# A change to a kernel

A Trainium2 kernel in Tile. Each change is traced through the code before it is run; then its result is given, and at the end why.

## The inputs

From the reference program:

~~~python
D_MODEL = 1024
BATCH = 1
SEQ = 1024
DEPTH = 1
CHUNK = 64
P_DIM = 256
SB_HEAD_DIM = 64
SB_WIDTH = 3 * D_MODEL // 8
SB_HEADS = SB_WIDTH // SB_HEAD_DIM
SB_QBLOCK = 128
ML_HEADS = 4
ML_WIDTH = 3 * D_MODEL // 8
ML_HEAD_DIM = ML_WIDTH // ML_HEADS
CONV_K = 4
SGU_WIDTH = D_MODEL - SB_WIDTH - ML_WIDTH
SGU_GROUPS = 4
SGU_GROUP_DIM = SGU_WIDTH // SGU_GROUPS
SGU_BLOCK = 128
IN_SPLITS = (SB_WIDTH, SB_WIDTH, SB_WIDTH, ML_WIDTH, ML_WIDTH, ML_WIDTH, ML_WIDTH, ML_HEADS, ML_HEADS, SGU_WIDTH, SGU_WIDTH)
N_IN = 3 * SB_WIDTH + 4 * ML_WIDTH + 2 * ML_HEADS + 2 * SGU_WIDTH
N_GROUPS = 4
EXPERTS_PER_GROUP = 8
N_EXPERTS = N_GROUPS * EXPERTS_PER_GROUP
TOP_K = 2
D_EXPERT = D_MODEL // 4
MOE_BLOCK = 512
EPS = 1e-6
kernel_name = "hymba_style_sb_mlstm_gmlp_hmoe_ple"
F32 = jnp.float32
~~~

The reference program's inputs, by name, type and shape:

~~~text
x: float32 [1, 1024, 1024]
p: float32 [1, 1, 1024, 256]
norm1_g: float32 [1, 1024]
w_in: float32 [1, 1024, 3208]
conv_w: float32 [1, 4, 768]
conv_b: float32 [1, 768]
igate_b: float32 [1, 4]
fgate_b: float32 [1, 4]
mnorm_g: float32 [1, 384]
sb_out_g: float32 [1, 384]
sgu_ln_g: float32 [1, 256]
sgu_ln_b: float32 [1, 256]
sgu_w: float32 [1, 4, 128, 128]
sgu_b: float32 [1, 4, 128]
sgu_out_g: float32 [1, 256]
w_out: float32 [1, 1024, 1024]
norm2_g: float32 [1, 1024]
router_gw: float32 [1, 1024, 4]
router_gb: float32 [1, 4]
router_ew: float32 [1, 1024, 32]
router_eb: float32 [1, 32]
w_gate: float32 [1, 32, 1024, 256]
w_up: float32 [1, 32, 1024, 256]
w_down: float32 [1, 32, 256, 1024]
ple_norm_g: float32 [1, 1024]
ple_gate_w: float32 [1, 1024, 1024]
ple_proj_w: float32 [1, 256, 1024]
final_g: float32 [1024]
~~~

## The kernel

This version passes the check below. Parts that the changes do not touch are left out, as marked.

~~~python
import math
from contextlib import ExitStack
import concourse.bass as bass
import concourse.tile as tile
from concourse import mybir
from concourse.bass import ds
from concourse.masks import make_identity
from concourse._compat import with_exitstack
F32 = mybir.dt.float32
F16 = mybir.dt.float16
I32 = mybir.dt.int32
AF = mybir.ActivationFunctionType
OP = mybir.AluOpType
# ... lines 14 to 16 left out
P = 128
S = 1024
D = 1024
NT = S // P
KT = D // P
EPS = 1e-6
SW = 64.0
ISW = 1.0 / SW
# ... lines 25 to 27 left out
HM = 4
DM = 96
WM = HM * DM
WU = 256
NG = 4
CQA, CKA, CVA = 0, 384, 768
CQB, CKB, CVB, COB = 1152, 1536, 1920, 2304
CUC = 2696
NE = 32
EPG = 8
DE = 256
CAP = 128
BIG = 1 << 20
ZCLAMP = 40.0
NB = WM + 8
# ... lines 43 to 49 stand in the diff
@with_exitstack
def hybrid_kernel(ctx, tc, x, p, norm1_g, w_in, conv_w, conv_b, igate_b, fgate_b, mnorm_g, sb_out_g,
                  sgu_ln_g, sgu_ln_b, sgu_w, sgu_b, sgu_out_g, w_out, norm2_g,
                  router_gw, router_gb, router_ew, router_eb, w_gate, w_up, w_down,
                  ple_norm_g, ple_gate_w, ple_proj_w, final_g, out, dbg=None, stop=99):
    nc = tc.nc
    dbg = dbg or {}
    def pool(c, name, bufs=1, side="left", space=None):
        kw = {"space": space} if space is not None else {"side": side, "reuse_waits": "tile"}
        return c.enter_context(tc.tile_pool(name=name, bufs=bufs, **kw))
    const = pool(ctx, "const")
    dram = pool(ctx, "dram", space=DRAM)
    ps = pool(ctx, "ps", 1, space=PSUM)
    small = pool(ctx, "small", 4)
    jk = const.tile([P, D], F16, name="jk")
    turn = {}
    def bank(which, name, dt=F32, n=512):
        i = turn.get(which, 0)
        turn[which] = i + 1
        b = which[i % len(which)]
        return ps.tile([P, n], dt, tag="b" + b, name=name)
# ... lines 71 to 73 left out
    def rows(src, n):
        return bass.AP(tensor=src.tensor, offset=src.offset, ap=[[0, P], [1, n]])
# ... lines 76 to 85 left out
    def split(hi, lo, src, scale):
        nc.scalar.activation(hi, src, AF.Copy, scale=scale)
        nc.vector.scalar_tensor_tensor(lo, src, scale, hi, op0=OP.mult, op1=OP.subtract)
    def mm3(o, a, w, first, last):
        nc.tensor.matmul(o, a[0], w[0], start=first, stop=False)
        nc.tensor.matmul(o, a[0], w[1], start=False, stop=False)
        nc.tensor.matmul(o, a[1], w[0], start=False, stop=last)
# ... lines 93 to 97 left out
    identh = const.tile([P, P], F16, name="identh")
    nc.vector.tensor_copy(identh, ident)
    negm = const.tile([P, P], F16, name="negm")
# ... lines 101 to 107 left out
    tri = const.tile([P, P], F16, name="tri")
# ... lines 109 to 111 left out
    ones = const.tile([P, P], F16, name="ones")
# ... lines 113 to 124 left out
    hn2s = dram.tile([S, 2 * D], F16, name="hn2s")
    h2s = dram.tile([S, D], F32, name="h2s")
    pps = dram.tile([S, D], F32, name="pps")
    tab = dram.tile([S * NE, 4], I32, name="tab")
    ys = dram.tile([2 * S, D], F32, name="ys")
    arena = pool(ctx, "arena").tile([P, 36 * S], F16, name="arena")
    def view(off, shape, dt):
        n = math.prod(shape[1:]) * (1 if dt == F16 else 2)
        v = arena[:, off // 2:off // 2 + n]
        if dt != F16:
# ... lines 135 to 140 left out
    class Slots:
        def __init__(self, **tags):
            self.tags, self.n = tags, dict.fromkeys(tags, 0)
        def tile(self, shape, dt, tag, name=None, bufs=None):
            offs = self.tags[tag]
            self.n[tag] += 1
            return view(offs[(self.n[tag] - 1) % len(offs)], shape, dt)
    hTh = view(0, [P, KT, S], F16)
    hTl = view(16384, [P, KT, S], F16)
    wp = Slots(wh=(32768, 39040), wl=(45312, 51584), wst=(57856, 60992, 64128), wst4=(57856, 60992, 64128, 67264), wo=(57856, 61952),
               zr=(67264, 68816, 70368), vn=(70368, 71920),
               Pm=(32768,), kt=(34816,), vw=(36352,), nd=(45312,), ycl=(46864, 47888))
    def awake(n, which="7"):
        pz = bank(which, f"awake{n}")
        for _ in range(n):
            nc.tensor.matmul(pz[:, :P], tri, ones, start=True, stop=True)
    def load_w(name, cols, tag="wst"):
        n = sum(c[1] for c in cols)
        wh = wp.tile([P, KT, NB], F16, "wh")
        wl = wp.tile([P, KT, NB], F16, "wl")
        parts = []
        def fetch():
            k0 = 2 * len(parts)
# ... lines 164 to 171 left out
            parts.append((wh[:, k0:k0 + 2, :n], wl[:, k0:k0 + 2, :n], st[:, :, :n]))
        for _ in wp.tags[tag]:
            fetch()
        return wh, wl, parts, fetch
    def split_w(W):
        def lo(h, l, st):
            nc.vector.scalar_tensor_tensor(l, st, SW, h, op0=OP.mult, op1=OP.subtract)
            W[3]()
        for n in range(KT // 2):
# ... lines 181 to 183 left out
            nc.scalar.activation(h, st, AF.Copy, scale=SW)
            yield
        lo(*W[2][-1])
    def proj(name, m, n, ops, halves=True):
        pz = bank("012", name)
        for k in range(KT):
            a, w = ops(k)
            mm3(pz[:m, :n], a, w, k == 0, k == KT - 1)
# ... lines 192 to 194 left out
    def projT(name, W, c0, m, half):
        sl = slice(half * 512, half * 512 + 512)
        return proj(name, m, 512, lambda k: ([w[:, k, c0:c0 + m] for w in W[:2]], (hTh[:, k, sl], hTl[:, k, sl])))
    def projN(name, W, n, t, halves=True):
        sl = slice(t * P, t * P + P)
# ... lines 200 to 204 left out
    woh = wop.tile([P, KT, D], F16, name="woh")
    wol = wop.tile([P, KT, D], F16, name="wol")
    gy = wop.tile([P, D], F32, name="gy")
# ... lines 208 to 213 left out
    at = pool(cA, "at", 2, "right")
    vp = pool(cA, "vp", 1, "right")
    V = vp.tile([P, NT, HA, 2, DA], F16, name="V")
    def qk_out(QK, qp, kp, half):
        QH, QL, KS = QK
        A, B = slice(0, 64), slice(64, 128)
        sl = slice(half * 512, half * 512 + 512)
        if qp is not None:
            for q, R in ((0, A), (1, B)):
                nc.scalar.activation(QH[R, q, sl], qp[R], AF.Copy, scale=ISW)
            for q, R in ((0, A), (1, B)):
                nc.vector.scalar_tensor_tensor(QL[R, q, sl], qp[R], ISW, QH[R, q, sl], op0=OP.mult, op1=OP.subtract)
# ... lines 226 to 229 left out
        else:
            for q, R in ((0, A), (1, B)):
                nc.scalar.activation(KS[R, q, sl], kp[R], AF.Copy, scale=ISW)
            for q, R, O in ((0, A, B), (1, B, A)):
                nc.vector.scalar_tensor_tensor(KS[O, q, sl], kp[R], ISW, KS[R, q, sl],
                                               op0=OP.mult, op1=OP.subtract)
    def proj_qk(j, W, QK, *halves):
        for half in halves:
            yield projT(f"pq{j}{half}", W, 0, P, half), lambda pz: qk_out(QK, pz, None, half)
            yield projT(f"pk{j}{half}", W, P, P, half), lambda pz: qk_out(QK, None, pz, half)
    def qk_tiles(j):
        if j % 2:
            return [wol[:, 2 * n:2 * n + 2] for n in range(3)]
        return [qkp.tile([P, 2, S], F16, name=f"{n}{j}", tag=n) for n in ("QH", "QL", "KS")]
    QKS = [qk_tiles(0)]
    with ExitStack() as cx:
        xp = pool(cx, "xp", 3, "right")
        g1 = xp.tile([P, D], F32, name="g1", bufs=1)
        vrow = xp.tile([64, P], F32, name="vrow", bufs=1)
        nc.vector.memset(vrow, 0.0)
        xs, rs = {}, {}
        def load(t):
            xs[t] = xp.tile([P, D], F32, name=f"x{t}", tag="x")
            nc.sync.dma_start(xs[t], x[0, t * P:(t + 1) * P, :])
        def root(t):
            rs[t] = rnorm(xs[t], D, f"r1_{t}", "n1")
        def norm(t):
            nc.vector.scalar_tensor_tensor(xs[t], xs[t], rs[t], g1, op0=OP.mult, op1=OP.mult)
        def turned(t):
            sl = slice(t * P, t * P + P)
            pts = []
            for k0 in (0, 4):
                pt = bank("56", f"pt{t}{k0}")
                for k in range(4):
                    nc.tensor.transpose(pt[:, k * P:(k + 1) * P], xs[t][:, (k0 + k) * P:(k0 + k + 1) * P], ident)
                pts.append((k0, pt.rearrange("p (k t) -> p k t", t=P)))
            for k0, pt in pts:
                split(hTh[:, k0:k0 + 4, sl], hTl[:, k0:k0 + 4, sl], pt, 1.0)
# ... lines 268 to 270 left out
        def values_out(t, pz):
            split(V[:, t, :, 0, :], V[:, t, :, 1, :], pz[:, :WA].rearrange("p (h d) -> p h d", d=DA), ISW)
        loads = [(vrow[16:40], conv_w[0].rearrange("j (k c) -> (j k) c", c=P)),
                 (vrow[40:46], conv_b[0].rearrange("(k c) -> k c", c=P)), (vrow[46:50], sgu_b[0]),
                 (gy[:, 0:WA], rows(sb_out_g, WA)), (gy[:, WA:WA + WM], rows(mnorm_g, WM)),
                 (gy[:, WA + WM:], rows(sgu_out_g, WU)),
                 (lgb[:, 0], rows(sgu_ln_g, WU)), (lgb[:, 1], rows(sgu_ln_b, WU))]
        def others_turned():
            pv = bank("56", "pvec")
            nc.tensor.transpose(pv[:, :64], vrow, ident[:64, :64])
            nc.vector.tensor_copy(vec, pv[:, :64])
            pt = bank("56", "psw")
# ... lines 283 to 285 left out
        sw = xp.tile([P, NG, P], F32, name="sw", bufs=1)
        load(0)
        nc.scalar.dma_start(g1, rows(norm1_g, D))
        with tc.manual_schedule(engines=FOUR):
# ... lines 290 to 294 left out
            turned(0)
# ... lines 296 to 302 left out
            for t in range(NT):
# ... lines 304 to 306 left out
                if t + 1 < NT:
                    turned(t + 1)
# ... lines 309 to 338 left out
    def advance(gens=side):
        for g in list(gens):
            if next(g, side) is side:
                gens.remove(g)
    def sgu(i):
# ... lines 344 to 352 left out
        for g in range(NG):
            nc.vector.tensor_scalar(vn[:, g], vt[:, g], mv[:, g, 0:1], r[:, g:g + 1], op0=OP.subtract, op1=OP.mult)
# ... lines 355 to 359 left out
        pm = bank("012", f"pm{i}")
# ... lines 361 to 364 left out
        for g in range(NG):
            gs = slice(g * 64, g * 64 + 64)
# ... lines 367 to 374 left out
    def uv_out(pz, a, t):
        nc.scalar.activation(uv[:, t, a], pz[:, :WU], AF.Copy, scale=ISW)
# ... lines 377 to 384 left out
    def sgu_all():
        live = []
        for n in range(2 * NT + 9):
            if n % 2 == 0 and n < 2 * NT:
                live.append(sgu(n // 2))
            for g in list(live):
                if next(g, side) is side:
# ... lines 392 to 394 left out
    def ob_out(pz, t):
# ... lines 396 to 401 left out
        nc.scalar.activation(zr, zr, AF.Exp, scale=-1.0)
# ... lines 403 to 410 left out
    def vb_out(pz, t):
        zr = wp.tile([P, HM, DM + 1], F32, "zr")
        nc.gpsimd.memset(zr[:, :, DM:], 1.0)
        nc.scalar.activation(zr[:, :, :DM], pz[:, :WM].rearrange("p (h d) -> p h d", h=HM), AF.Copy, scale=ISW)
# ... lines 415 to 421 left out
    def conv_out(pz, jj, half):
# ... lines 423 to 426 left out
        nc.scalar.activation(cx_[:, 3 + half * 512:3 + half * 512 + 512], pz, AF.Copy, scale=ISW)
# ... lines 428 to 430 left out
        ca = ev.tile([P, S], F32, name=f"ca{jj}", tag="ca", bufs=3)
# ... lines 432 to 437 left out
        sg = ev.tile([P, S], F32, name=f"cs{jj}", tag="ca", bufs=3)
# ... lines 439 to 442 left out
        nc.scalar.activation(sg, sg, AF.Exp, scale=-1.0)
# ... lines 444 to 451 left out
    def gate_rows():
# ... lines 453 to 462 left out
        pt = bank("012", "grt")
# ... lines 464 to 474 left out
        nc.vector.scalar_tensor_tensor(lf, lf, 0.0, ga, op0=OP.min, op1=OP.subtract)
# ... lines 476 to 478 left out
        pt = bank("012", "gre")
# ... lines 480 to 482 left out
        be = mi[:, HM + R:2 * R + HM]
# ... lines 484 to 488 left out
        pt = bank("012", "grm")
# ... lines 490 to 493 left out
        nc.vector.tensor_tensor(nm, ga, m0, op=OP.subtract)
        nc.sync.dma_start(mxd, nm)
        nc.vector.tensor_tensor(li, li, ga, op=OP.subtract)
# ... lines 497 to 500 left out
        nc.scalar.activation(e3, m0, AF.Exp, scale=-1.0, bias=gb[:, 2:3])
        yield
        pt = bank("012", "grc")
# ... lines 504 to 508 left out
    def w_out_all():
# ... lines 510 to 513 left out
        live = [fetch(0), fetch(1)]
        for k in range(KT):
            yield
            split(woh[:, k], wol[:, k], live.pop(0), SW)
            if k + 2 < KT:
                live.append(fetch(k + 2))
    class Step:
        def __init__(self, h, i):
            self.h, self.i, self.n = h, i, (i + 1) * P
        def scores(self):
            QH, QL, KS = QKS[self.h // 2]
            h, i, n, q = self.h, self.i, self.n, self.h % 2
            tsl = slice(i * P, i * P + P)
            self.z = []
            for s0 in range(0, n, 512):
                m = min(512, n - s0)
                pz = bank("34", f"z{h}{i}{s0}")
# ... lines 531 to 541 left out
        def softplus(self):
            self.sp = at.tile([P, self.w], F32, name=f"sp{self.h}{self.i}", tag=f"sp{self.w}", bufs=1)
            nc.scalar.activation(self.sp[:, :self.n], self.zc[:, :self.n], AF.Exp)
            nc.scalar.activation(self.sp[:, :self.n], self.sp[:, :self.n], AF.Ln, bias=one1)
        def sums(self):
# ... lines 547 to 549 left out
            nc.gpsimd.tensor_tensor(self.zc[:, :n], self.zc[:, :n], sp, op=OP.subtract)
        def weights(self):
            nc.scalar.activation(self.zc[:, :self.n], self.zc[:, :self.n], AF.Exp)
        def turned(self):
            h, i = self.h, self.i
            self.t = []
            for s0 in range(0, i + 1, 4):
                m = min(4, i + 1 - s0)
                pt = bank("56", f"at{h}{i}{s0}")
                for b in range(m):
                    nc.tensor.transpose(pt[:, b * P:(b + 1) * P], self.zc[:, (s0 + b) * P:(s0 + b + 1) * P], ident)
                self.t.append((m, pt))
        def high(self):
            self.a = []
            for s, (m, pt) in enumerate(self.t):
                ah = at.tile([P, 512], F16, name=f"ah{self.h}{self.i}{s}", tag="ah", bufs=3)
                nc.scalar.activation(ah[:, :m * P], pt[:, :m * P], AF.Copy)
                self.a.append(ah)
        def low(self):
            for s, (m, pt) in enumerate(self.t):
                al = at.tile([P, 512], F16, name=f"al{self.h}{self.i}{s}", tag="al", bufs=3)
                nc.vector.tensor_tensor(al[:, :m * P], pt[:, :m * P], self.a[s][:, :m * P], op=OP.subtract)
                self.a[s] = [(self.a[s][:, b * P:(b + 1) * P], al[:, b * P:(b + 1) * P]) for b in range(m)]
        def values(self):
            self.pa = bank("7", f"av{self.h}{self.i}")[:, :P].rearrange("p (l d) -> p l d", l=2)
# ... lines 575 to 592 left out
    class Rows:
        def __init__(self, c):
            self.c, self.sl, self.early = c, slice(c * P, c * P + P), c < 2
        def tile(self, shape, tag, bufs=1):
            if self.early:
                return wp.tile(shape, F32, tag)
            return m3.tile(shape, F32, name=f"{tag}{self.c}", tag=tag, bufs=bufs)
        def bank(self, which, name):
            return bank("012" if self.early else which, name)
# ... lines 602 to 615 left out
        def load_x(self):
            self.xt = o2.tile([P, D], F32, name=f"xr{self.c}", tag="xr")
            nc.sync.dma_start(self.xt, x[0, self.sl, :])
        def chunk(self):
# ... lines 620 to 626 left out
            self.scale()
# ... lines 628 to 637 left out
        def scores(self):
            c, qk = self.c, self.qk
            pS = self.bank("2", f"pS{c}")
            for h in range(HM):
                nc.tensor.matmul(pS[:, h * P:(h + 1) * P], qk[:, HM + h], qk[:, h], start=True, stop=True)
            if c < NT - 1:
                pk = self.bank("3", f"pkt{c}")
# ... lines 645 to 648 left out
            if c < NT - 1:
                self.kt = self.tile([P, HM * DM], "kt")
                nc.scalar.activation(self.kt, pk[:, :HM * DM], AF.Copy)
                self.vw = self.tile([P, HM, DM + 1], "vw")
                nc.gpsimd.tensor_tensor(self.vw, self.va, bc(COLS[:, 1, c], DM + 1), op=OP.mult)
        def reads(self):
            c = self.c
            pn = self.bank("4", f"pn{c}")
# ... lines 657 to 659 left out
            if c:
                pi = self.bank("5", f"pi{c}")
# ... lines 662 to 678 left out
        def state(self):
# ... lines 680 to 682 left out
            pc = self.bank("3", f"pcs{c}")
# ... lines 684 to 692 left out
        def scale(self):
# ... lines 694 to 700 left out
        def turned(self):
            t = self.c
            self.yT = o2.tile([P, 2, KT, P], F16, name=f"yT{t}", tag="yT")
            pts = []
            for a, y in enumerate((ya[:, t], self.yb)):
                pt = bank("67", f"yt{t}{a}")
                for b in range(3):
                    nc.tensor.transpose(pt[:, b * P:(b + 1) * P], y[:, b * P:(b + 1) * P], ident)
                nc.tensor.transpose(pt[:, 3 * P:], self.yc[:, a * P:(a + 1) * P], ident)
                pts.append(pt.rearrange("p (k t) -> p k t", t=P))
            for a, pt in enumerate(pts):
                split(self.yT[:, 0, 4 * a:4 * a + 4], self.yT[:, 1, 4 * a:4 * a + 4], pt, 1.0)
        def out_mm(self, nh, j0=0, j1=KT):
            ns = slice(nh * 512, nh * 512 + 512)
            if j0 == 0:
                self.po = bank("01", f"po{self.c}{nh}")
            for j, k in list(enumerate(KMAP))[j0:j1]:
                mm3(self.po, (self.yT[:, 0, j], self.yT[:, 1, j]), (woh[:, k, ns], wol[:, k, ns]), j == 0, j == KT - 1)
        def residual(self, nh):
            t = self.c
            if nh == 0:
                self.h2 = o3.tile([P, D], F32, name=f"h2{t}", tag="h2")
            ns = slice(nh * 512, nh * 512 + 512)
            nc.vector.scalar_tensor_tensor(self.h2[:, ns], self.po, ISW, self.xt[:, ns], op0=OP.mult, op1=OP.add)
            if nh:
# ... lines 726 to 728 left out
                self.r = rnorm(self.h2, D, f"ro{t}", "no")
        def normed(self):
            t = self.c
            nc.vector.scalar_tensor_tensor(self.xt, self.h2, self.r, g2, op0=OP.mult, op1=OP.mult)
            self.hl = o2.tile([P, 2, D], F16, name=f"hl{t}", tag="hl")
            nc.scalar.activation(self.hl[:, 0], self.xt, AF.Copy)
            eng = nc.vector if t == NT - 1 else nc.gpsimd
            eng.tensor_tensor(self.hl[:, 1], self.xt, self.hl[:, 0], op=OP.subtract)
            eng = nc.gpsimd if t == NT - 1 else nc.sync
            eng.dma_start(hn2s[self.sl, :], self.hl.rearrange("p a n -> p (a n)"))
        def hidden(self):
            t = self.c
            self.hT = o2.tile([P, 2, KT, P], F16, name=f"h2T{t}", tag="h2T", bufs=1)
            for a in range(2):
                pt = bank("67", f"h2t{t}{a}", F16, 1024)
                for k in range(KT):
                    nc.tensor.transpose(pt[:, k * P:(k + 1) * P], self.hl[:, a, k * P:(k + 1) * P], identh)
                (nc.vector.tensor_copy if a and t < NT - 1 else nc.scalar.copy)(self.hT[:, a], pt.rearrange("p (k t) -> p k t", t=P))
        def logits(self):
            t = self.c
            pr = self.pr = bank("5", f"pr{t}")[:, :72].rearrange("p (a n) -> p a n", a=2)
# ... lines 750 to 753 left out
        def route(self):
# ... lines 755 to 765 left out
            nc.vector.tensor_scalar(gx, gl, gm, None, op0=OP.subtract)
# ... lines 767 to 773 left out
            em = sm(NE, "em")
# ... lines 775 to 781 left out
            nc.vector.tensor_tensor(dx, mx[:, 1:2], mx[:, 0:1], op=OP.subtract)
# ... lines 783 to 785 left out
            self.M = [sm(NE, "M1"), sm(NE, "M2")]
            for k in range(2):
                nc.vector.tensor_scalar(self.M[k], ei, xf[:, k:k + 1], None, op0=OP.is_equal)
            self.Mh = sm(NE, "Mh", F16)
# ... lines 790 to 795 left out
        def slots(self, which="4"):
            t, sm, M = self.c, self.sm, self.M
            pp_ = bank(which, f"ppos{t}")[:, :NE]
# ... lines 799 to 801 left out
            slot = sm(NE, "slot")
            nc.vector.scalar_tensor_tensor(slot, pp_, float(NE), ei, op0=OP.mult, op1=OP.add)
            sf = sm(2, "sf")
            for k in range(2):
                nc.vector.scalar_tensor_tensor(M[k], M[k], 1.0, slot, op0=OP.mult, op1=OP.mult, accum_out=sf[:, k:k + 1])
            si = sm(2, "si", I32)
            for k in range(2):
# ... lines 809 to 812 left out
                for o in sc:
                    tc.declare_no_dep(s_.ins, o.ins, reason="distinct rows")
                sc.append(s_)
    def projections():
# ... lines 817 to 828 left out
        def run(groups, first, name):
            for g, (mms, then) in enumerate(groups):
                for pz in mms:
                    if pz is not None:
# ... lines 833 to 851 left out
    with tc.manual_schedule(engines=FOUR):
# ... lines 853 to 861 left out
        for s in range(NSLOT + 2):
            if state["sgu"] and state["wvb"]:
                if wo is not None:
                    side.append(wo)
                    wo = None
            if m2 is None and state["conv"] == 6 and state["gates"] and state["vb"] > 1:
# ... lines 868 to 874 left out
                DC = m2.tile([DM, NT, HM], F32, name="DC", bufs=1)
                Cst = m2.tile([DM, HM, DM + 1], F32, name="Cst", bufs=1)
# ... lines 877 to 879 left out
            if m2 is not None and s - first in (1, 3):
                side.append(T[(s - first) // 2].chunk())
            for g in fresh:
                if next(g, side) is not side:
# ... lines 884 to 902 left out
            stage(s - 4, "turned")
            stage(s, "scores")
            advance(quick)
            if DEBUG:
                print(s, done, state, m2 is not None, wo is None)
# ... lines 908 to 912 left out
    wst = Slots(wst=(0, 8192, 16384, 24576, 32768))
# ... lines 914 to 919 left out
    g2 = lo.tile([P, D], F32, name="g2")
    wr = lo.tile([P, KT, 2, 36], F16, name="wr")
# ... lines 922 to 924 left out
    nc.gpsimd.dma_start(g2, rows(norm2_g, D))
# ... lines 926 to 928 left out
    split(wr[:, :, 0], wr[:, :, 1], wrs, SW)
    nc.gpsimd.dma_start(rb[:, 0:4], rows(router_gb, 4))
    nc.gpsimd.dma_start(rb[:, 4:36], rows(router_eb, 32))
    fill = view(69632, [P, NE * S // P // 4, 4], I32)
# ... lines 933 to 938 left out
    ei = lo.tile([P, NE], F32, name="ei")
    nc.gpsimd.iota(ei, pattern=[[1, NE]], base=0, channel_multiplier=0, allow_small_or_imprecise_dtypes=True)
# ... lines 941 to 946 left out
    Macc = lo.tile([P, NE], F16, name="Macc")
# ... lines 948 to 950 left out
    class Expert:
        def __init__(self, e, w, wst, g, wx=None, tb=None, xg=None):
            self.e, self.w, self.wst, self.g, self.wx, self.tb, self.xg = e, w, wst, g, wx, tb, xg
            self.st = [None] * 3
        def fetch(self, wst, a, q=nc.sync):
            if a < 2:
                st = wst.tile([P, KT, DE], F32, name=f"gst{self.e}{a}", tag="wst")
            else:
                st = wst.tile([P, 2, D], F32, name=f"dst{self.e}", tag="wst")
            q.dma_start(st, self.w[a].rearrange("(k q) n -> q k n", q=P))
            self.st[a] = st
        def free(self, a, now=True):
            if now and self.e != "o":
                assert parts[len(gone)] == (self.e, a)
                gone.append((self.e, a))
        def split_g(self, a, half=None):
            if a == 0 and not half:
                self.gw = [self.g.tile([P, KT, 2 * DE], F16, name=f"g{p_}{self.e}", tag=f"g{p_}") for p_ in "hl"]
            cs = slice(a * DE, (a + 1) * DE)
            ks = slice(0, KT) if half is None else slice(half * 4, half * 4 + 4)
            split(self.gw[0][:, ks, cs], self.gw[1][:, ks, cs], self.st[a][:, ks], SW)
            self.free(a, half != 0)
        def split_d(self):
            if self.e == "o":
                self.dw = [xg.rearrange("p a k n -> p (a k n)").rearrange("p (k n) -> p k n", k=2) for xg in xgs[:2]]
# ... lines 976 to 982 stand in the diff
            nc.gpsimd.indirect_dma_start(
                out=self.xg.rearrange("p a k n -> p (a k n)"), out_offset=None, in_=hn2s,
# ... lines 985 to 991 stand in the diff
                    nc.tensor.transpose(pt[:, k * P:(k + 1) * P], self.xg[:, a, k], identh)
                (nc.vector.tensor_copy if a else nc.scalar.copy)(self.xT[:, a], pt.rearrange("p (k t) -> p k t", t=P))
        def up(self):
            self.pg = bank("23", f"pg{self.e}")
            for k in range(KT):
                mm3(self.pg, (self.xT[:, 0, k], self.xT[:, 1, k]), (self.gw[0][:, k], self.gw[1][:, k]), k == 0, k == KT - 1)
        def act(self):
            sg_ = self.wx.tile([P, DE], F32, name=f"sgl{self.e}", tag="sgl", bufs=1)
            nc.scalar.activation(sg_, self.pg[:, :DE], AF.Silu, scale=ISW)
            self.hm = self.wx.tile([P, DE], F32, name=f"hm{self.e}", tag="hm")
            nc.vector.scalar_tensor_tensor(self.hm, self.pg[:, DE:], ISW, sg_, op0=OP.mult, op1=OP.mult)
        def hidden(self):
            ph = bank("4", f"ph{self.e}")
            for k in range(2):
                nc.tensor.transpose(ph[:, k * P:(k + 1) * P], self.hm[:, k * P:(k + 1) * P], ident)
            self.hT = self.wx.tile([P, 2, 2, P], F16, name=f"hT{self.e}", tag="hT")
            split(self.hT[:, 0], self.hT[:, 1], ph[:, :2 * P].rearrange("p (k t) -> p k t", t=P), 1.0)
        def down(self):
            self.pd = []
            for nh in range(2):
                ns = slice(nh * 512, nh * 512 + 512)
                pd = bank("56", f"pd{self.e}{nh}")
                for k in range(2):
                    mm3(pd, (self.hT[:, 0, k], self.hT[:, 1, k]), (self.dw[0][:, k, ns], self.dw[1][:, k, ns]),
                        k == 0, k == 1)
                self.pd.append(pd)
        def scaled(self):
            self.yo = self.wx.tile([P, D], F32, name=f"yo{self.e}", tag="yo")
            for nh, pd in enumerate(self.pd):
                nc.scalar.activation(self.yo[:, nh * 512:nh * 512 + 512], pd, AF.Copy, scale=self.tb.bitcast(F32)[:, 2:3])
        def scatter(self):
            s_ = nc.gpsimd.indirect_dma_start(
                out=ys, out_offset=bass.IndirectOffsetOnAxis(ap=self.tb[:, 1:2], axis=0),
                in_=self.yo, in_offset=None, bounds_check=2 * S - 1, oob_is_err=False)
            if self.e != "o":
                for o in ysc:
                    tc.declare_no_dep(s_.ins, o.ins, reason="distinct rows")
                ysc.append(s_)
        def run(self):
            for a in range(3):
                self.fetch(self.wst, a)
                if a < 2:
                    self.split_g(a)
                else:
                    self.split_d()
            self.gather()
            for f in (self.turned, self.up, self.act, self.hidden, self.down, self.scaled, self.scatter):
                f()
    E = [Expert(e, (w_gate[0, e], w_up[0, e], w_down[0, e]), wst, gpool) for e in range(NE)]
    yaf = ya.rearrange("p t n -> p (t n)")
    parts = [(0, 0), (0, 1), (1, 0), (1, 1)]
    for e in range(NE):
        parts += [(e + 2, 0), (e + 2, 1), (e, 2)] if e and e + 2 < NE else [(e, 2)] if e else [(0, 2), (2, 0), (2, 1)]
    gone, used = [], []
    def feed(*pools, q=nc.sync):
        for w in pools:
            e, a = parts[len(used)]
            E[e].fetch(w, a, q)
            used.append(w)
    def refill():
        while len(used) < len(parts) and len(used) - NSLOTS < len(gone):
            feed(used[len(used) - NSLOTS])
    def slot(name):
        w = used[len(used) - NSLOTS]
        assert len(used) - NSLOTS < len(gone)
        used.append(w)
        return w.tile([P, KT, DE], F32, name=name, tag="wst").rearrange("p k n -> p (k n)")
    feed(*[wst] * NWST)
    def at_(c, f, *a):
        if 0 <= c < NT:
            getattr(T[c], f)(*a)
    cnt = const.tile([1, NE], F32, name="cnt")
    mxi = const.tile([1, 1], I32, name="mxi")
    cnti = const.tile([1, NE], I32, name="cnti")
    mxc = const.tile([1, 1], F32, name="mxc")
    zero = const.tile([P, 1], F16, name="zero")
    tabs = const.tile([P, NE, 4], I32, name="tabs")
    def counts():
        pcn = bank("2", "pcn")[:, :NE]
# ... lines 1071 to 1076 left out
        nc.gpsimd.dma_start(tabs, tab[0:P * NE].rearrange("(q e) c -> q e c", e=NE))
    with tc.manual_schedule(engines=FOUR):
        T[0].turned()
        T[2].decay()
        T[2].load_y()
        for s in range(2, NT + 1):
            at_(s - 3, "residual", 1)
            at_(s, "scores")
            at_(s - 1, "turned")
# ... lines 1086 to 1091 left out
            at_(s - 4, "hidden")
            at_(s - 2, "residual", 0)
            at_(s - 2, "out_mm", 1)
            at_(s, "scale")
            for i in HALVES.get(s, ()):
                E[i // 4].split_g(i % 4 // 2, i % 2)
                if i % 2:
                    feed(wst)
# ... lines 1100 to 1111 left out
        T[n - 2].hidden()
# ... lines 1113 to 1116 left out
        T[n - 1].hidden()
# ... lines 1118 to 1122 left out
        T[n].hidden()
        T[n - 1].route()
        nc.gpsimd.dma_start(h2s[T[n].sl, :], T[n].h2)
        T[n].logits()
        T[n - 1].slots("01")
        T[n].route()
        T[n].slots("01")
        counts()
        E[0].split_d()
    cO.close()
    cM.close()
    cR.close()
    fg, g3 = yaf[:, 0:D], yaf[:, D:2 * D]
    ws3 = pool(ctx, "ws3", NWS3)
    feed(*[ws3] * NWS3)
# ... lines 1138 to 1147 stand in the diff
        if 0 <= e < NE:
            getattr(E[e], f)(*a)
    over = nc.values_load(mxi, min_val=0, max_val=S)
    with tc.If(over > CAP):
        with tc.tile_pool(name="ovc", bufs=1, side="right") as ovc:
            with tc.For_i(0, NE) as e:
                with tc.For_i(1, S // CAP) as b:
                    n_e = nc.values_load(cnti[:, ds(e, 1)], min_val=0, max_val=S)
                    with tc.If(n_e > b * CAP):
                        tb = ovc.tile([P, 4], I32, name="tbo")
                        nc.gpsimd.dma_start(tb, tab.rearrange("(b q e) c -> b q e c", q=CAP, e=NE)[ds(b, 1), :, ds(e, 1), :]
                                            .rearrange("b q e c -> q (b e c)"))
                        sq = lambda w: w[0, ds(e, 1)].rearrange("o k n -> (o k) n")
                        Expert("o", (sq(w_gate), sq(w_up), sq(w_down)), ovc, ovc, ovc, tb, xgs[-1]).run()
    wx = pool(c5, "wx", 2, "right")
    for e in range(NE):
        E[e].tb, E[e].xg, E[e].wx = tabs[:, e], xgs[e % NX], wx
    h3s = []
    def load_h3(t, q=nc.sync):
        h3 = ((hp, pin, pws)[t // 2] if t < 6 else Y[1]).rearrange("p (t n) -> p t n", t=2)[:, t % 2]
        q.dma_start(h3, h2s[t * P:(t + 1) * P, :])
        h3s.append(h3)
    pg_ = []
    def gate_w(nh, n, *parts):
        if n == 0 and "h" in parts:
            pg_.append([gpool.tile([P, KT, 2 * DE], F16, name=f"pg{a}{nh}", tag=f"g{a}") for a in "hl"])
        hi, lo = (w[:, :, n * DE:(n + 1) * DE] for w in pg_[nh])
        if "h" in parts:
            nc.scalar.activation(hi, pst[2 * nh + n].rearrange("p (k n) -> p k n", k=KT), AF.Copy, scale=SW)
        if "l" in parts:
            nc.vector.scalar_tensor_tensor(lo, pst[2 * nh + n].rearrange("p (k n) -> p k n", k=KT), SW, hi, op0=OP.mult, op1=OP.subtract)
    ptr = {}
    def embed_t(g):
        ptr[g] = bank("27", f"ptr{g}")
        for i in range(4):
            nc.tensor.transpose(ptr[g][:, i * P:(i + 1) * P], pin[:, (4 * g + i) * P:(4 * g + i + 1) * P], ident)
    def embed_split(g):
        pt = ptr[g].rearrange("p (t k n) -> p t k n", t=2, k=2)
        split(pT[:, 2 * g:2 * g + 2, 0], pT[:, 2 * g:2 * g + 2, 1], pt, 1.0)
    class Gate:
        def __init__(self, t):
            self.t, self.sl = t, slice(t * P, t * P + P)
        def embed_mm(self, nh):
            ns = slice(nh * 512, nh * 512 + 512)
            if nh == 0:
                self.pq = pqs[self.t % 5]
            pd = bank("47", f"ppd{self.t}{nh}")
            for k in range(2):
                mm3(pd, (pT[:, self.t, 0, k], pT[:, self.t, 1, k]), (pw[:, 0, k, ns], pw[:, 1, k, ns]), k == 0, k == 1)
            nc.scalar.activation(self.pq[:, ns], pd, AF.Copy, scale=ISW)
        def load(self):
            t = self.t
            if t > 1:
                load_h3(t, nc.gpsimd)
            self.h3 = h3s[t]
            self.y0 = (Y + pst + Y[:1])[t].rearrange("p (k n) -> p k n", k=2)
            nc.sync.dma_start(self.y0, ys.rearrange("(k s) n -> s k n", k=2)[self.sl])
        def add(self):
# ... lines 1206 to 1208 left out
            self.r = rnorm(self.h3, D, f"rg{self.t}", "n3")
        def norm(self):
            self.hn = g5.tile([P, D], F32, name=f"hn{self.t}", tag="hn")
            nc.vector.scalar_tensor_tensor(self.hn, self.h3, self.r, g3, op0=OP.mult, op1=OP.mult)
        def turned(self):
            t = self.t
            self.hT = g5.tile([P, 2, KT, P], F16, name=f"h3T{t}", tag="h3T")
            for k0 in range(0, KT, 4):
                pt = bank("01", f"h3t{t}{k0}")
                for k in range(4):
                    nc.tensor.transpose(pt[:, k * P:(k + 1) * P], self.hn[:, (k0 + k) * P:(k0 + k + 1) * P], ident)
                split(self.hT[:, 0, k0:k0 + 4], self.hT[:, 1, k0:k0 + 4], pt.rearrange("p (k t) -> p k t", t=P), 1.0)
        def mm(self, nh):
            if nh == 0:
                self.gt = g5.tile([P, D], F32, name=f"gt{self.t}", tag="gt")
            self.pg = bank("2356", f"pgt{self.t}{nh}")
            for k in range(KT):
                mm3(self.pg, (self.hT[:, 0, k], self.hT[:, 1, k]), (pg_[nh][0][:, k], pg_[nh][1][:, k]), k == 0, k == KT - 1)
        def gate(self, nh):
            ns = slice(nh * 512, nh * 512 + 512)
            nc.scalar.activation(self.gt[:, ns], self.pg, AF.Tanh, scale=0.5 * ISW)
            nc.vector.scalar_tensor_tensor(self.gt[:, ns], self.gt[:, ns], 1.0, self.pq[:, ns], op0=OP.add, op1=OP.mult)
# ... lines 1231 to 1235 left out
                                 accum_out=self.sq[:, nh:nh + 1])
        def out(self):
            if self.t < NT - 1:
                r = rnorm(self.h3, D, f"rf{self.t}", "n4")
                nc.vector.scalar_tensor_tensor(self.gt, self.h3, r, fg, op0=OP.mult, op1=OP.mult)
                nc.sync.dma_start(out[0, self.sl, :], self.gt)
                return
            self.square(1)
            nc.vector.tensor_tensor(self.sq[:, 0:1], self.sq[:, 0:1], self.sq[:, 1:2], op=OP.add)
            r = rsq(self.sq[:, 0:1], 1, D, f"rf{self.t}", "n4")
            for nh in range(2):
                ns = slice(nh * 512, nh * 512 + 512)
                nc.vector.scalar_tensor_tensor(self.gt[:, ns], self.h3[:, ns], r, fg[:, ns], op0=OP.mult, op1=OP.mult)
                (nc.scalar if nh else nc.sync).dma_start(out[0, self.sl, ns], self.gt[:, ns])
    G = [Gate(t) for t in range(NT)]
    def at_g(t, f, *a):
        if 0 <= t < NT:
            getattr(G[t], f)(*a)
    def late(i):
        for n in ((0,), (1, 2, 3))[i] if 0 <= i < 2 else ():
            nc.gpsimd.dma_start(pst[n].rearrange("p (k n) -> p k n", k=KT),
                                ple_gate_w[0][:, n * DE:(n + 1) * DE].rearrange("(k q) n -> q k n", q=P))
        if i == 2:
            nc.gpsimd.dma_start(g3, rows(ple_norm_g, D))
            load_h3(0, nc.gpsimd)
        if i == 3:
            load_h3(1, nc.gpsimd)
    with tc.manual_schedule(engines=FOUR):
# ... lines 1264 to 1270 stand in the diff
            refill()
            if e == NE - 3:
                pin, pws, *pst = [slot(n) for n in ("pin", "pws", "pg0", "pg1", "pg2", "pg3")]
                nc.sync.dma_start(pin.rearrange("p (t n) -> p t n", t=NT), p[0, 0].rearrange("(t q) n -> q t n", q=P))
                nc.sync.dma_start(pws.rearrange("p (k n) -> p k n", k=2),
                                  ple_proj_w[0].rearrange("(k q) n -> q k n", q=P))
            if e == NE - 2:
                pw = slot("pw").bitcast(F16).rearrange("p (a k n) -> p a k n", a=2, k=2)
                pT = slot("pT").bitcast(F16).rearrange("p (t a k n) -> p t a k n", t=NT, a=2, k=2)
                hp = slot("hp")
            at_e(e - 2, "scatter")
            late(e - NE + 2)
            if e == NE + 1:
                break
            at_e(e + NX, "gather")
            at_e(e, "up")
            if e == NE - 1:
                E[e].split_d()
                nc.scalar.activation(pw[:, 0], pws.rearrange("p (k n) -> p k n", k=2), AF.Copy, scale=SW)
                embed_t(0)
            at_e(e, "act")
            at_e(e + 1, "turned")
            at_e(e, "hidden")
            if e == NE - 1:
                nc.vector.scalar_tensor_tensor(pw[:, 1], pws.rearrange("p (k n) -> p k n", k=2), SW, pw[:, 0], op0=OP.mult, op1=OP.subtract)
                embed_split(0)
                embed_t(1)
            at_e(e + 2, "split_g", 0)
            at_e(e + 2, "split_g", 1)
            at_e(e - 1, "down")
            if 0 < e < NE - 1:
                at_e(e, "split_d")
            if e >= NE - 1:
                embed_split(e - NE + 2)
                embed_t(e - NE + 3)
            at_e(e - 1, "scaled")
# ... lines 1307 to 1314 stand in the diff
        G[1].load()
        G[2].load()
        gate_w(0, 0, "h", "l")
        G[0].embed_mm(0)
        G[0].embed_mm(1)
        gate_w(0, 1, "h", "l")
        G[1].embed_mm(0)
        G[1].embed_mm(1)
        gate_w(1, 0, "h", "l")
        G[2].embed_mm(0)
        G[2].embed_mm(1)
        G[3].embed_mm(0)
        G[0].add()
        G[3].embed_mm(1)
        G[4].embed_mm(0)
        G[4].embed_mm(1)
        G[0].norm()
        G[0].turned()
# ... lines 1333 to 1335 left out
        nc.gpsimd.dma_start(fg, rows(final_g, D))
        for t in range(NT + 1):
# ... lines 1338 to 1343 left out
            if t:
                at_g(t + 2, "add")
                at_g(t + 1, "turned")
# ... lines 1347 to 1352 left out
            else:
                G[1].turned()
                G[2].add()
            at_g(t + 2, "norm")
_INS = ['x', 'p', 'norm1_g', 'w_in', 'conv_w', 'conv_b', 'igate_b', 'fgate_b', 'mnorm_g', 'sb_out_g',
        'sgu_ln_g', 'sgu_ln_b', 'sgu_w', 'sgu_b', 'sgu_out_g', 'w_out', 'norm2_g',
        'router_gw', 'router_gb', 'router_ew', 'router_eb', 'w_gate', 'w_up', 'w_down',
        'ple_norm_g', 'ple_gate_w', 'ple_proj_w', 'final_g']
# ... lines 1361 to 1381 left out
~~~

## The check

Each version is built for the chip and then run in the instruction-level simulator with its race detector on. The run must end, and the outputs must be finite and agree with the reference within bounds. A version can fail by a data race, a semaphore race, a deadlock, NaN or inf, wrong values, a read of memory that it has not written, or a refusal by the build. The simulator fills memory that was never written with NaN and refuses most reads of bytes that still belong to an earlier tile. Tile gives a tile its slot at its first write; tiles of one tag take their slots in the order in which the code first writes them, while other ready work may be reordered; a deadlock over slots is found when the kernel is built.

## Change 1, to the kernel above

~~~diff
--- before.py
+++ after.py
@@ -43,7 +43,9 @@
 DEBUG=0
 NWST = 5
 NWS2 = 4
-NWS3 = 4
+NWS3 = 3
+EARLY = 2
+NX = 4
 NSLOTS = NWST + NWS2 + NWS3
 HALVES = {3: (0,), 4: (1,), 5: (2,), 6: (3,), 7: (4, 5), 8: (6, 7)}
 FOUR = {mybir.EngineType.PE, mybir.EngineType.Activation, mybir.EngineType.DVE, mybir.EngineType.Pool}
@@ -976,7 +978,7 @@
             elif self.e == 0:
                 self.dw = [yaf[:, a * D:(a + 1) * D].bitcast(F16).rearrange("p (k n) -> p k n", k=2) for a in range(2)]
             else:
-                self.dw = [self.wx.tile([P, 2, D], F16, name=f"d{p_}{self.e}", tag=f"d{p_}") for p_ in "hl"]
+                self.dw = [self.wx.tile([P, 2, D], F16, name=f"d{p_}{self.e}", tag=f"d{p_}", bufs=1) for p_ in "hl"]
             split(self.dw[0], self.dw[1], self.st[2], SW)
             self.free(2)
         def gather(self):
@@ -985,7 +987,7 @@
                 in_offset=bass.IndirectOffsetOnAxis(ap=self.tb[:, 0:1], axis=0),
                 bounds_check=S - 1, oob_is_err=False)
         def turned(self):
-            self.xT = self.wx.tile([P, 2, KT, P], F16, name=f"xT{self.e}", tag="xT")
+            self.xT = self.wx.tile([P, 2, KT, P], F16, name=f"xT{self.e}", tag="xT", bufs=1)
             for a in range(2):
                 pt = bank("01", f"xt{self.e}{a}", F16, 1024)
                 for k in range(KT):
@@ -1138,10 +1140,9 @@
     ws2 = pool(ctx, "ws2", NWS2, "right")
     c5 = ExitStack()
     xgp = pool(ctx, "xgp", 1, "right")
-    xgs = [xgp.tile([P, 2, KT, P], F16, name=f"xg{i}") for i in range(2)]
+    xgs = [xgp.tile([P, 2, KT, P], F16, name=f"xg{i}") for i in range(NX - 1)]
     xgs.append(yaf[:, 2 * D:].bitcast(F16).rearrange("p (a k n) -> p a k n", a=2, k=KT))
-    NX = len(xgs)
-    feed(*[ws2] * NWS2)
+    feed(*[ws2] * EARLY)
     for xg in xgs:
         nc.vector.tensor_copy(xg.rearrange("p a k n -> p (a k n)"), zero.to_broadcast([P, 2 * D]))
     def at_e(e, f, *a):
@@ -1264,7 +1265,7 @@
         nc.scalar.activation(jk[:, :1], zero, AF.Silu)
         E[0].gather()
         E[1].gather()
-        feed(wst, q=nc.gpsimd)
+        feed(*[ws2] * (NWS2 - EARLY), wst, q=nc.gpsimd)
         E[2].gather()
         E[0].turned()
         for e in range(NE + 2):
@@ -1307,8 +1308,8 @@
         embed_split(3)
         c5.close()
         pqp = pool(ctx, "pqp", 1, "right")
-        pqs = [xg.rearrange("p a k n -> p (a k n)").bitcast(F32) for xg in xgs[:-1]]
-        pqs += [pqp.tile([P, D], F32, name=f"pq{n}") for n in range(6 - NX)]
+        pqs = [xg.rearrange("p a k n -> p (a k n)").bitcast(F32) for xg in xgs[:-1]][:5]
+        pqs += [pqp.tile([P, D], F32, name=f"pq{n}") for n in range(5 - len(pqs))]
         g5 = pool(ctx, "g5", 2, "right")
         Y = [slot(f"y{n}") for n in range(3)]
         G[0].load()
~~~

### Trace

1. The hunks in order.
- Constants: `NWS3` 4 to 3, new `EARLY = 2` and `NX = 4`. `NSLOTS` becomes 12.
- `split_d`: tags `dh` and `dl` in `wx` get `bufs=1`. The pool itself is `pool(c5, "wx", 2, "right")`.
- `Expert.turned`: tag `xT` gets `bufs=1`.
- `xgs`: three tiles of `xgp` plus the `yaf` view, four in all. `feed(*[ws2] * EARLY)` loads two parts where four were loaded.
- Start of the manual region: two `ws2` feeds and one `wst` feed on the Pool queue.
- Gate phase: `pqs` takes the first xg buffers, and `pqp` fills the list up to five.

2. Staging count. `feed(*[wst] * NWST)` uses parts 0 to 4. `HALVES` holds odd values 1, 3, 5, 7, so four more `wst` feeds give parts 5 to 8. Then come three `ws3` (9 to 11), two `ws2` (12, 13), two `ws2` (14, 15) and one `wst` (16), so `len(used)` is 17. `gone` holds (0,0), (0,1), (1,0), (1,1), (0,2), which is 5. 17 − 5 = 12 = `NSLOTS`, so at e = 0 `refill()` tests 5 < 5 and does nothing. The next feed takes `used[5]`, which is `wst`, the pool of part 5, (2,0). The cycle agrees with the pools.

3. Do the tail slots still satisfy `assert len(used) - NSLOTS < len(gone)`? After trip e ≥ 1, `gone` is 7 + 3e, up to e = 29. At the start of e = 29 it is 91 and `used` is full at 96. Six slots take it to 102, and the last tests 101 − 12 = 89 < 91. At e = 30 `gone` is 94, and three slots test up to 104 − 12 = 92. The three `Y` slots test 93, 94 and 95 against 96. All hold, the last one exactly. Indices 96 to 99 are `ws2`, 100 to 104 `wst`, 105 to 107 `ws3`. That is 4, 5 and 3 tiles for pools of 4, 5 and 3 buffers.

4. Space. `ws3` loses 8192 bytes a partition and `xgp` gains 4096. `wx` loses 8192 for `dh`/`dl` and 4096 for `xT`. `pqp` goes from three tiles to two, −4096. No phase grows, the one with `ovc` included. `[P, D]` views of the xg tiles are 2048 fp16 = 1024 fp32, so the bitcast fits, and `pqs` has 3 + 2 = 5 entries for `self.t % 5`.

5. `xT` with one buffer. In trip e the code has `at_e(e, "up")` and then `at_e(e + 1, "turned")`. `up(e)` is the last reader of `xT(e)` and stands before the transposes on PE. The copies of `turned(e + 1)` on Act and DVE wait for `up(e)`, which needs only `gw(e)`, split in trip e − 2 or earlier. The first trip (`E[0].turned()` before the loop) and e = 30 behave alike. One buffer costs overlap only.

6. `dh`/`dl` with one buffer, middle trip e = 10. `at_e(e - 1, "down")` reads `dw(9)`, then `if 0 < e < NE - 1: at_e(e, "split_d")` writes `dw(10)`. The last reader stands before the new writer. `down(9)` needs `hT(9)`, made in trip 9, and `dw(9)`. No circle. At e = 1, `dw(0)` is in `yaf` and takes no slot.

7. Does the last trip keep that order? At e = 31 the second condition is false, and the split comes from the earlier block:
`if e == NE - 1:` / `E[e].split_d()`.
It stands after `at_e(e, "up")` and before `at_e(e, "act")`, `at_e(e, "hidden")` and `at_e(e - 1, "down")`. `dw(30)` was written at the end of trip 30, and its reader `E[30].down()` comes only later in trip 31. So the first write of `dh31`, an activation on Act, needs the only `dh` slot, still held by `dh30`.

8. Can PE reach `down(30)` meanwhile? The loop is inside `tc.manual_schedule(engines=FOUR)`, with PE, Activation, DVE and Pool in `FOUR`, so those engines keep the written order. PE in trip 31 has `up(31)`, `embed_t(0)`, then the transposes of `hidden(31)`, `embed_t(1)`, then `down(30)`.
- `hidden(31)` on PE reads `self.hm` of expert 31.
- `hm` is written by DVE in `act(31)` from `sg_`.
- `sg_` is written by `nc.scalar.activation(sg_, ..., AF.Silu ...)` on Act.
- That Silu stands behind the activation of `E[31].split_d()` on Act.
- That activation waits for the release of `dh30`, whose readers are the matmuls of `down(30)`.
- `down(30)` stands behind `hidden(31)` on PE.
The circle closes. The Trainium skill's PSUM page says that ScalarE's queue is strict FIFO and that matmuls go in program order, so the engines cannot step round it either. `embed_t(0)` also waits in this stretch only on `pin` and its bank, and does not matter. With two buffers `dh31` would take the slot of `dh29`, free since `down(29)` in trip 30; the new `bufs=1` removes exactly that.

9. Gathers. Before the loop come `E[0].gather()`, `E[1].gather()` and `E[2].gather()`. In the loop `at_e(e + NX, "gather")` at e = 0 now means expert 4. Who gathers expert 3? No line does; the hunk shows every line between the `with` and the `for`. `E[3].turned()` at e = 2 reads `xgs[3]`, the `yaf` view, which holds the zeros of the `tensor_copy` loop, or overflow rows if that branch ran. Expert 3 would then scatter zeros, or results of those overflow rows, for its tokens, finite but wrong. This is a second and independent fault.

10. Reuse of the other xg buffers: `gather(e + 4)` in trip e overwrites `xgs[e % 4]`, last read by `turned(e)` in trip e − 1, or before the loop for 0. Tile orders it. `pqs[0..2]` are written after trip 31, when experts 28 to 30 have been turned.

11. Weighing. Two faults stand: the slot circle over `dh`/`dl` in trip 31, and the missing gather of expert 3. The first depends on no data, and a deadlock over slots is found when the kernel is built, before any value exists. The second would be met only in a completed run, as wrong values. The forecast is a deadlock at `E[31].split_d()`.

Verdict before the run: it deadlocks (chance of passing: 2 in 100).

### Result

The version deadlocked.

~~~text
DeadlockException: Deadlock detected!
Tile dh31_9714 (needed by I-9716, InstActivation from kernel.py::89) is waiting for a slot of tag 'dh' of pool 'wx' (bufs=1); all of that tag's slots are held by dh30_9676.
Tile ptr0_9719 (needed by I-9720, InstMatmult from kernel.py::1184) is waiting for a slot of tag 'b2' of pool 'ps' (bufs=1); all of that tag's slots are held by pg31_9689.
If the tiles on a line above must be live at the same time, raise bufs= for their tag or give some of them another tag.
  line 1378, in kernel: with _tile.TileContext(nc) as tc:
~~~

## Trying a fix

Steps 7 and 8 found it: `dh31_9714`, needed by activation I-9716, waits for `dh30_9676` under bufs=1. `ptr0_9719` waits on bank `b2`, held by `pg31_9689`, because `act(31)` is stuck behind that activation. Step 9's missing gather of expert 3 needs mending too.

~~~diff
--- before.py
+++ after.py
@@ -1268,4 +1268,5 @@
         feed(*[ws2] * (NWS2 - EARLY), wst, q=nc.gpsimd)
         E[2].gather()
+        E[3].gather()
         E[0].turned()
         for e in range(NE + 2):
@@ -1287,5 +1288,4 @@
             at_e(e, "up")
             if e == NE - 1:
-                E[e].split_d()
                 nc.scalar.activation(pw[:, 0], pws.rearrange("p (k n) -> p k n", k=2), AF.Copy, scale=SW)
                 embed_t(0)
@@ -1300,5 +1300,5 @@
             at_e(e + 2, "split_g", 1)
             at_e(e - 1, "down")
-            if 0 < e < NE - 1:
+            if 0 < e < NE:
                 at_e(e, "split_d")
             if e >= NE - 1:
~~~

In trip 31 `split_d` now follows `down(30)`, so `dh30` and `dl30` have met their last reader, and `act(31)` can release `pg31` for `ptr0`. `down(31)` comes in trip 32, after the split. `gone` still ends at 96 before the `Y` slots. Expert 3 is gathered before its turn, and the loop goes on with expert 4. No space is added. The remaining risk is the left-out lines and a hidden fault in the new staging order. Chance of passing: 88 in 100.

The patched version passed the check.

The run confirms that the patch cures the fault under the check; the patched version was not run on a chip. `bufs=1` stays on `dh` and `dl`. What is given up is the early split of expert 31, which now follows `down(30)`. Moving `down(30)` ahead of the early split would also put the last reader first. The added gather of expert 3 was not run alone, so its need rests on the code.

## Why change 1 failed

The rule comes from the code and the message: engines in `tc.manual_schedule(engines=FOUR)` keep the written order, and a tag with one buffer must be released before its next first write. In the earlier passing kernel the default of two in `wx` let the last expert take the slot freed by `down(29)`, so the early split was harmless.

On a chip. The build stops while the instructions are being ordered, so no program exists and nothing reaches a chip.

The trace in hindsight. Steps 7 and 8 decided it. Step 8 is false where it says `embed_t(0)` "does not matter". PE stops there, since it comes before `hidden(31)` and its bank is freed only after `act(31)`; the longer circle through `hidden(31)` lies behind it. Step 5 is false in "needs only `gw(e)`": `up(e)` also needs `xT(e)` and a bank of `bank("23", ...)`. The counts 17, 91, 94 and 96 hold on recount.

The second fault, no gather for expert 3, follows from the code: 0, 1, 2 before the loop, then e + 4. No run showed it, since the build stopped first.

To carry over. When a tag drops to one buffer in a hand-ordered loop, check in every special trip, the last above all, that the old tile's last reader can run without anything that stands behind the new tile's first write. A reader written before that write is the simple case; a reader written after it is safe only if it stands on another engine and neither it nor anything before it there waits on the blocked engine's later work. Follow PSUM bank holders too. When a prefetch distance grows, check that the prologue covers each index.
